# A change to a kernel

A Trainium2 kernel in raw Bass. Each change is traced through the code before it is run; then its result is given, and at the end why.

## The inputs

From the reference program:

~~~python
D_MODEL = 1024
BATCH = 1
SEQ = 512
DEPTH = 1
MEM_LEN = 256
EPS = 1e-6
NSA_HEADS = 8
NSA_KV_GROUPS = 2
NSA_HEAD_DIM = 128
CMP_BLOCK = 32
CMP_STRIDE = 16
CMP_HIDDEN = 256
SEL_BLOCK = 64
N_SELECT = 16
WINDOW = 512
Q_BLOCK = 128
ROPE_THETA = 500000.0
ROT_DIM = NSA_HEAD_DIM // 4
RET_HEADS = 4
RET_QK_DIM = 64
RET_V_DIM = 128
RET_CHUNK = 128
RET_THETA = 10000.0
MEM_HEADS = 4
MEM_HEAD_DIM = 128
NSA_WIDTH = NSA_HEADS * NSA_HEAD_DIM
RET_WIDTH = RET_HEADS * RET_V_DIM
MEM_WIDTH = MEM_HEADS * MEM_HEAD_DIM
MIX_WIDTH = NSA_WIDTH + RET_WIDTH + MEM_WIDTH
NSA_KV_WIDTH = NSA_KV_GROUPS * NSA_HEAD_DIM
IN_SPLITS = (NSA_WIDTH, 3 * 2 * NSA_KV_WIDTH, 3 * NSA_HEADS, RET_HEADS * RET_QK_DIM,
             RET_HEADS * RET_QK_DIM, RET_WIDTH, MEM_WIDTH, MIX_WIDTH)
IN_WIDTH = 6168
kernel_name = "hymba_nsa_retention_memory_layer"
_drawn_inputs = setup_inputs
def setup_inputs(seed: int = 0) -> dict:
    key = jax.random.key(seed)
    ks = jax.random.split(key, 20)
    f32 = jnp.float32
    def w(k, shape, fan_in):
        return jax.random.normal(k, shape, f32) * (fan_in ** -0.5)
    def gain(k, shape):
        return 1.0 + 0.05 * jax.random.normal(k, shape, f32)
    x = jax.random.normal(ks[0], (BATCH, SEQ, D_MODEL), f32)
    mem = jax.random.normal(ks[1], (BATCH, MEM_LEN, D_MODEL), f32)
    offsets = jax.random.randint(ks[2], (BATCH, 1), 0, 1024, dtype=jnp.int32)
    positions = (offsets + jnp.arange(SEQ, dtype=jnp.int32)[None, :]).astype(jnp.int32)
    L = DEPTH
    return {
        "x": x,
        "mem": mem,
        "positions": positions,
        "norm_pre": gain(ks[3], (L, D_MODEL)),
        "w_in": w(ks[4], (L, D_MODEL, IN_WIDTH), D_MODEL),
        "cmp_pos_k": 0.1 * jax.random.normal(ks[5], (L, CMP_BLOCK, NSA_HEAD_DIM), f32),
        "cmp_w1_k": w(ks[6], (L, CMP_BLOCK * NSA_HEAD_DIM, CMP_HIDDEN), CMP_BLOCK * NSA_HEAD_DIM),
        "cmp_w2_k": w(ks[7], (L, CMP_HIDDEN, NSA_HEAD_DIM), CMP_HIDDEN),
        "cmp_pos_v": 0.1 * jax.random.normal(ks[8], (L, CMP_BLOCK, NSA_HEAD_DIM), f32),
        "cmp_w1_v": w(ks[9], (L, CMP_BLOCK * NSA_HEAD_DIM, CMP_HIDDEN), CMP_BLOCK * NSA_HEAD_DIM),
        "cmp_w2_v": w(ks[10], (L, CMP_HIDDEN, NSA_HEAD_DIM), CMP_HIDDEN),
        "ret_gn": gain(ks[11], (L, RET_WIDTH)),
        "mem_norm": gain(ks[12], (L, D_MODEL)),
        "w_mem_kv": w(ks[13], (L, D_MODEL, 2 * MEM_WIDTH), D_MODEL),
        "w_out": w(ks[14], (L, MIX_WIDTH, D_MODEL), MIX_WIDTH),
        "norm_post": gain(ks[15], (L, D_MODEL)),
    }
def setup_inputs(seed=0):
    import zlib
    import numpy as np
    out = dict(_drawn_inputs(seed))
    spreads = {}
    factors = {'cmp_pos_k': 64.0,
     'mem_norm': 8.0,
     'cmp_w1_k': 6.692,
     'cmp_w2_k': 6.772,
     'cmp_pos_v': 8.0,
     'cmp_w1_v': 2.682,
     'ret_gn': 8.0}
    for name, (base, spread) in spreads.items():
        noise = np.random.default_rng([zlib.crc32(name.encode()), seed]).standard_normal(out[name].shape)
        drawn = base * np.exp(spread * noise) if base else spread * noise
        out[name] = __import__('jax').numpy.asarray(drawn.astype(out[name].dtype))
    for name, factor in factors.items():
        out[name] = (out[name] * factor).astype(out[name].dtype)
    return out
~~~

## The kernel

This version passes the check below. Parts that the changes do not touch are left out, as marked.

~~~python
import math
from contextlib import ExitStack
import numpy as np
import concourse.bass as bass
from concourse import mybir
F32 = mybir.dt.float32
F32R = mybir.dt.float32r
I32 = mybir.dt.int32
ACT = mybir.ActivationFunctionType
ALU = mybir.AluOpType
AX = mybir.AxisListType
P = 128
D = 1024
T = 512
MEM = 256
EPS = 1e-6
DH = 128
GROUPS, PER_GROUP = 2, 4
HEADS = GROUPS * PER_GROUP
RET_HEADS, RET_QK, RET_V = 4, 64, 128
MEM_HEADS = 4
CMP_BLOCK, CMP_STRIDE, CMP_HIDDEN = 32, 16, 256
N_CMP = (T - CMP_BLOCK) // CMP_STRIDE + 1
CMP_COLS = 32
ROT_DIM = DH // 4
NSA_THETA, RET_THETA = 500000.0, 10000.0
SCALE = DH ** -0.5
NEG = -2.0 ** 100
KT = D // P
TT = T // P
MT = MEM // P
MIX_TILES = HEADS + RET_HEADS + MEM_HEADS
NSA0, RET0, MEM0 = 0, HEADS, HEADS + RET_HEADS
VP = 4
VC = 256
GC = 3 * HEADS // VP
VW = VC + GC
SLAB = 4 * VW
RING = 4
MIX_RING = 3
LEAD = 2
KEYS = CMP_COLS + 2 * T
W1_C = 4
BLK_N = GROUPS * N_CMP
BLK_W = CMP_BLOCK * BLK_N + (P - BLK_N)
OUT_ORDER = [*range(RET0, MIX_TILES), *range(NSA0, RET0)]
C_Q, C_KV, C_G = 0, HEADS * DH, HEADS * DH + 6 * GROUPS * DH
C_RQ = C_G + 3 * HEADS
C_RK = C_RQ + RET_HEADS * RET_QK
C_RV = C_RK + RET_HEADS * RET_QK
C_MQ = C_RV + RET_HEADS * RET_V
C_GATE = C_MQ + MEM_HEADS * DH
def kv_col(branch, kv, group):
    return C_KV + ((branch * 2 + kv) * GROUPS + group) * DH
S_GPRE, S_GMEM, S_GN = 0, KT, 2 * KT
S_FREQ = S_GN + RET_HEADS
S_POS = S_FREQ + 4
S_W2 = S_POS + 2 * CMP_BLOCK
S_COLS = S_W2 + 2 * 2 * DH
def schedule():
    s = [("norm", "mem", 0)]
    for h in range(MEM_HEADS):
        s += [("slab", "memk", h), ("square", "x", h)]
    for v in range(4):
        s += [("slab", "memv", v)]
        if v < 2:
            s += [("scale", "x", 2 * v), ("scale", "x", 2 * v + 1)]
    s += [("norm", "x", 0)]
    s += [("slab", "v", 0), ("angles", "rot", 0), ("slab", "v", 1), ("tables", "rot", 0)]
    s += [("slab", "v", v) for v in range(2, 2 * VP)]
    s += [("slab", "memq", h) for h in range(MEM_HEADS)]
    beside = {1: ("retq", 0), 2: ("retq", 1), 4: ("retk", 0), 5: ("retk", 1), 7: ("kc", 0)}
    for u in range(2 * MEM_HEADS):
        s += [("mem", "att", u)] + ([("late", *beside[u])] if u in beside else [])
    s += [("mem", "flush", 0)]
    for h, (kind, n) in enumerate([("kc", 1), ("vc", 0), ("vc", 1), ("ks", 0)]):
        s += [("ret", "scores", h)]
        if h:
            s += [("ret", "values", h - 1)]
        if h > 1:
            s += [("ret", "turn", h - 2)]
        s += [("slab", kind, n)]
    s += [("ret", "values", RET_HEADS - 1), ("ret", "turn", RET_HEADS - 2)]
    s += [("sum", "k", 0), ("blocks", "k", 0), ("slab", "gate", MEM0), ("ret", "turn", RET_HEADS - 1), ("slab", "ks", 1)]
    for n, fill in enumerate([("gate", MEM0 + 1), ("kw", 0), ("gate", MEM0 + 2), None]):
        s += [("slab", "w1k", 2 * n), ("slab", "w1k", 2 * n + 1)] + ([("slab", *fill)] if fill else [])
        if n == 1:
            s += [("sum", "v", 0)]
    s += [("hidden", "k", 0), ("blocks", "v", 0), ("slab", "kw", 1), ("mlp", "k", 0)]
    for n, fill in enumerate([("gate", MEM0 + 3), ("gate", RET0), ("q", 0), None]):
# ... lines 91 to 99 left out
    s += [("slab", "gate", NSA0 + h) for h in range(HEADS - 2, HEADS)]
    s += [("slab", "out", n) for n in range(MIX_TILES)]
    return s
SCHEDULE = schedule()
SLABS = [(kind, n) for what, kind, n in SCHEDULE if what in ("slab", "late")]
LATE = {after: slab[1:] for slab, after in zip(SCHEDULE, SCHEDULE[1:]) if slab[0] == "late"}
PAIRS = GROUPS * 2 * TT
def pair_of(p):
    return p // (2 * TT), p % TT, 2 * (p // TT % 2)
def parts_of_step(kind, n, hh):
    if kind == "flush":
        return [(PAIRS - 2, 1), (PAIRS - 1, 0), (PAIRS - 1, 1)][hh]
    p, part = (n - 2, 1) if hh == 0 else (n - 1, 0)
    return (p, part) if p >= 0 else None
def blocks_of_part(p, part):
    i = pair_of(p)[1]
    cut = (i + 1) // 2
    return [-1, *range(cut)] if part == 0 else list(range(cut, i + 1))
# ... lines 118 to 137 left out
T_USED, O_USED = count_uses()
PJ_KINDS = ("memk", "memq", "retq", "retk", "kc", "vc", "ks", "kw", "q", "gate")
def slab_words(kind):
    return SLAB if kind == "v" else D
def build(nc, x, mem, positions, small, gpost, w_proj, w_val, w_mem, w_cmp, w_out, out):
    ctx = ExitStack()
    with ctx:
        at = [16512]
        def sb(name, shape, dt=F32, offset=None):
            size = 4 * int(np.prod(shape[1:]))
            if offset is None:
                offset = at[0]
                at[0] += (size + 31) // 32 * 32
            return nc.alloc_sbuf_tensor_at(name, shape, dt, offset=offset)
        def sem(name):
            return ctx.enter_context(nc.semaphore(name))
# ... lines 154 to 159 left out
        mixed_at = at[0]
        mixed = sb("mixed", [P, MIX_TILES, T])
        keys_at = at[0]
        keys_hi, keys_lo = (sb(f"keys_{p}", [P, GROUPS, KEYS], F32R) for p in ("hi", "lo"))
# ... lines 164 to 234 left out
        S_Y = MT + TT
        ps = ctx.enter_context(nc.psum_tensor("ps", [P, 8, 512], F32))
        S_, O_, PJ_, T_ = 0, 3, 4, 6
# ... lines 238 to 272 left out
        def turn_bank(kind, k):
            return ps[:, (PJ_ + k) % KT, 0:MEM] if kind == "mem" else ps[:, (2 + k) % KT, :]
        def val_bank(piece):
            return PJ_ if piece % 2 == 0 else 0
        def wait_slab_used(e, kind, n):
            e.wait_ge(slab_used, SLABS.index((kind, n)) + 1)
        def wait_t_drained(e, uses):
            e.wait_ge(t_drained[0], (uses + 1) // 2)
            if uses >= 2:
                e.wait_ge(t_drained[1], uses // 2)
        def wait_pj_all_drained(e, uses):
            e.wait_ge(pj_drained[0], (uses + 1) // 2)
            e.wait_ge(pj_drained[1], uses // 2)
        def gated_by(t):
            return [s for s in SLABS if s[0] == "gate"].index(("gate", t)) + 1
        def wait_head_out(e, t):
            if t >= MEM0:
                step = ("mem", "flush", 0) if t == MIX_TILES - 1 else ("mem", "att", 2 * (t - MEM0) + 2)
                e.wait_ge(o_drained, O_USED[step])
            elif t >= RET0:
                k = T_USED["ret", "turn", t - RET0] - 1
                e.wait_ge(t_drained[k % 2], k // 2 + 1)
            else:
                p = t // 2 * TT + TT - 1
                e.wait_ge(o_drained, O_USED[("pair", "att", p + 2) if p + 2 < PAIRS else ("pair", "flush", 0)])
        RET_PROJ = [("retq", 0), ("retq", 1), ("retk", 0), ("retk", 1)]
        Z_ORDER = [s for s in SLABS if s[0] in ("retq", "retk", "ks", "kw", "q", "gate")]
        ROT_ORDER = [s for s in SLABS if s[0] in ("kc", "ks", "kw", "q")]
        HI_ORDER = [s for s in SLABS if s[0] in ("ks", "kw", "q")]
        PJ_ORDER = [s for s in SLABS if s[0] in PJ_KINDS]
        Z_INDEX = {s: i for i, s in enumerate(Z_ORDER)}
        ROT_INDEX = {s: i for i, s in enumerate(ROT_ORDER)}
        HI_INDEX = {s: i for i, s in enumerate(HI_ORDER)}
        SPLIT_ORDER = [s for s in PJ_ORDER if s[0] in ("memk", "memq")]
        def wait_pj_drained(e, kind, n):
            j = PJ_ORDER.index((kind, n))
            e.wait_ge(pj_drained[j % 2], j // 2 + 1)
        def pj_bank(kind, n):
            return PJ_ + PJ_ORDER.index((kind, n)) % 2
        def z_key_dst(t_hi_or_lo, kind, n):
            if kind == "q":
                return (q_hi if t_hi_or_lo == "hi" else q_lo)[:, n, :]
            keys = keys_hi if t_hi_or_lo == "hi" else keys_lo
            v = keys[:, n, CMP_COLS:].rearrange("p (j b k) -> p b j k", b=2, k=P)
            return v[:, 0 if kind == "ks" else 1, :, :]
        def blocks_of(t):
            return t.rearrange("p (j k) -> p j k", k=P)
        @block.sync
        def _(sp):
            sp.dma_start(mem_nat[:, :, :], mem.rearrange("(t p) d -> p t d", p=P)).then_inc(ld_mem, 16)
            sp.dma_start(par[:, :], small).then_inc(ld_par, 16)
            src = {}
            for i, s in enumerate([s for s in SLABS if s[0] in ("memq", "retq", "retk", "kc", "vc", "ks", "kw", "q", "gate")]):
                src[s] = w_proj[i]
            for v in range(2 * VP):
                src["v", v] = w_val[v]
            for h in range(MEM_HEADS):
                src["memk", h] = w_mem[h]
                src["memv", h] = w_mem[MEM_HEADS + h]
            for n in range(8):
                src["w1k", n] = w_cmp[n]
                src["w1v", n] = w_cmp[8 + n]
            for n in range(MIX_TILES):
                src["out", n] = w_out[n]
            for n, s in enumerate(SLABS):
                if s == ("out", 0):
                    sp.wait_ge(s_full, 2 * MEM_HEADS + 2 * PAIRS)
                    sp.dma_start(x_res[:, :, :], x.rearrange("(t p) d -> p t d", p=P)).then_inc(ld_res, 16)
                    sp.dma_start(gpost_b[:, :], gpost.partition_broadcast(P)).then_inc(ld_post, 16)
                if n >= RING:
                    sp.wait_ge(slab_used, n - RING + 1)
                w = slab_words(s[0])
                sp.dma_start(slab_raw[n % RING][:, 0:w], src[s]).then_inc(slab_loaded[n % RING], 16)
                if n == RING - 1:
                    sp.dma_start(x_nat[:, :, :], x.rearrange("(t p) d -> p t d", p=P)).then_inc(ld_x, 16)
            for u in range(2 * TT):
                t, c = u // 2, slice(u % 2 * T, (u % 2 + 1) * T)
                sp.wait_ge(y_ready, u + 1)
                sp.dma_start(out[t * P:(t + 1) * P, c], y_sb[t % 2][:, c]).then_inc(y_stored[u], 16)
            for u in range(2 * TT):
                sp.wait_ge(y_stored[u], 16)
        @block.gpsimd
        def _(pool):
            count = [0]
            def link(ins):
                count[0] += 1
                ins.then_inc(pool_step, 1)
                pool.wait_ge(pool_step, count[0])
            link(pool.memset(ident[:, :], 0.0))
            pool.affine_select(out=ident[:, :], in_=ident[:, :], compare_op=ALU.not_equal, fill=1.0, base=0,
                               pattern=[[-1, P]], channel_multiplier=1).then_inc(consts_ready, 1)
            pool.memset(power[:, :], -0.5).then_inc(consts_ready, 1)
            def power_of(dst, src, ready, n, signal):
                pool.wait_ge(ready, n)
                pool.wait_ge(consts_ready, 2)
                w = src.shape[-1]
                pool.tensor_tensor(dst, src, power[:, 0:w], ALU.pow).then_inc(signal, 1)
            power_of(rstd[:, 0:MT], meansq[:, 0:MT], meansq_ready, 1, rstd_ready)
            power_of(rstd[:, 2:2 + TT], meansq[:, 2:2 + TT], meansq_ready, 2, rstd_ready)
            link(pool.memset(masks_f[:, :], 0.0))
            cw = TT * CMP_COLS
            for i in range(TT):
                m = masks_f[:, (TT - 1 - i) * CMP_COLS:(TT - i) * CMP_COLS]
                pool.affine_select(out=m, in_=m, compare_op=ALU.is_ge, fill=NEG, base=i * P - (CMP_BLOCK - 1),
                                   pattern=[[-CMP_STRIDE, CMP_COLS]], channel_multiplier=1).then_inc(consts_ready, 1)
            m = masks_f[:, cw:]
            pool.affine_select(out=m, in_=m, compare_op=ALU.is_ge, fill=NEG, base=0,
                               pattern=[[0, 2], [-1, P]], channel_multiplier=1).then_inc(consts_ready, 1)
            pool.memset(vc_hi[:, :, :].bitcast(F32), 0.0).then_inc(consts_ready, 1)
            pool.memset(vc_lo[:, :, :].bitcast(F32), 0.0).then_inc(consts_ready, 1)
            pool.wait_ge(turned_x, KT)
            pool.iota(decay_i[:, :], [[1, T]], base=0, channel_multiplier=-1).then_inc(decay_iota, 1)
            wait_slab_used(pool, "memv", 3)
            pool.memset(ret_q[:, :, :], 0.0).then_inc(decay_ready, 1)
            pool.wait_ge(decay_exp, RET_HEADS)
# ... lines 388 to 410 left out
        def _(act):
            count = [0]
            def link(ins):
                count[0] += 1
                ins.then_inc(act_step, 1)
                act.wait_ge(act_step, count[0])
            act.dma_start(posi[:, :], positions.partition_broadcast(P)).then_inc(ld_pos, 16)
            n_split = [0]
            def split():
                n = n_split[0]
                if n == len(SLABS):
                    return
                n_split[0] += 1
                act.wait_ge(slab_loaded[n % RING], 16 * (n // RING + 1))
                w = slab_words(SLABS[n][0])
                act.activation(slab_hi[n % RING][:, 0:w], slab_raw[n % RING][:, 0:w], ACT.Copy).then_inc(slab_hi_ready, 1)
            t_uses, s_uses, o_uses, z_uses, pvs = [0], [0], [0], [0], [0]
            t_marks = []
            def take_t():
                k = t_uses[0]
                t_uses[0] += 1
                act.wait_ge(t_full, k + 1)
                return k
            def turned_block(w):
                k = take_t()
                if pvs[0] >= 2:
                    act.wait_ge(pv_done, pvs[0] - 1)
                pvs[0] += 1
                act.activation(pt_hi[k % 2][:, 0:w], ps[:, T_ + k % 2, 0:w], ACT.Copy).then_inc(t_hi, 1)
            def head_out(dst, src):
                o_uses[0] += 1
                act.wait_ge(pv_done, pvs[0])
                act.activation(dst, src, ACT.Copy).then_inc(o_drained, 1)
# ... lines 444 to 452 left out
            def mem_turned(u):
                turned_block(T)
                t_marks.append(t_uses[0])
            def mem_out(u):
                h, half = u // 2, u % 2
                head_out(mixed[:, MEM0 + h, half * 2 * P:(half + 1) * 2 * P], ps[:, O_, 0:2 * P])
# ... lines 459 to 478 left out
            def pair_turned(p, part):
                for j in blocks_of_part(p, part):
                    turned_block(2 * P if j < 0 else T)
                if part == 1:
                    t_marks.append(t_uses[0])
            def pair_out(p):
                g, i, h0 = pair_of(p)
                m0 = NSA0 + PER_GROUP * g + h0
                head_out(mixed[:, m0:m0 + 2, i * P:(i + 1) * P], ps[:, O_, 0:2 * P].rearrange("p (h q) -> p h q", h=2))
# ... lines 488 to 498 left out
            def take_z():
                k = z_uses[0]
                z_uses[0] += 1
                if k >= 2:
                    act.wait_ge(z_done, k - 1)
                return z[k % 2]
            def project(kind, n):
                if kind in ("memk", "memq"):
                    wait_slab_used(act, kind, n)
                    src, dst = ps[:, pj_bank(kind, n), :], mq_hi[:, n, :]
                    if kind == "memk":
                        src, dst = src[:, 0:MEM], mk_hi[:, n, :]
                    act.activation(dst, src, ACT.Copy).then_inc(pj_hi, 1)
                elif kind == "memv" and n == 3:
                    wait_slab_used(act, "memv", 3)
                    act.activation(mv_hi[:, :, :], ps[:, S_:S_ + 2, :], ACT.Copy).then_inc(memv_hi, 1)
                elif kind == "v" and n % 2:
                    piece = n // 2
                    bank = val_bank(piece)
                    wait_slab_used(act, "v", n)
                    src = ps[:, bank:bank + 4, :]
                    if piece < 2:
                        act.activation(v_hi[:, :, piece * VC:(piece + 1) * VC], src[:, :, 0:VC], ACT.Copy).then_inc(val_copied, 1)
                    else:
                        act.activation(ret_v[:, :, (piece - 2) * VC:(piece - 1) * VC], src[:, :, 0:VC], ACT.Copy).then_inc(val_copied, 1)
                    if piece:
                        act.wait_ge(val_drained, piece)
                    act.activation(gate_t[:, :, :], src[:, :, VC:VW], ACT.Tanh, scale=0.5).then_inc(val_tanh, 1)
                elif kind in ("retq", "retk"):
                    wait_slab_used(act, kind, n)
                    t = take_z()
                    for b in range(4):
                        act.activation(t[32 * b:32 * b + 32, :], ps[32 * (b ^ 1):32 * (b ^ 1) + 32, pj_bank(kind, n), :],
                                       ACT.Copy).then_inc(ret_swapped, 1)
                elif kind in ("kc", "vc", "ks", "kw", "q"):
                    wait_slab_used(act, kind, n)
                    if kind in ("kc", "vc"):
                        dst = z_cmp[:, (2 if kind == "vc" else 0) + n, :]
                    else:
                        dst = take_z()[:, :]
                    j = PJ_ORDER.index((kind, n))
                    act.activation(dst, ps[:, PJ_ + j % 2, :], ACT.Copy).then_inc(pj_drained[j % 2], 1)
                    finish_rot()
                    if kind != "vc":
                        pending.append((kind, n))
                elif kind == "gate":
                    finish_rot()
                    wait_slab_used(act, kind, n)
                    t = take_z()
                    act.activation(t[:, :], ps[:, pj_bank(kind, n), :], ACT.Tanh, scale=0.5).then_inc(gate_tanh, 1)
            def late_split(*step):
                if step in LATE:
                    split()
            def late_project(*step):
                if step in LATE:
                    project(*LATE[step])
            def mixed_hi(n):
                if n >= MIX_RING:
                    act.wait_ge(slab_used, SLABS.index(("out", 0)) + n - MIX_RING + 1)
                t = OUT_ORDER[n]
                act.wait_ge(z_done, Z_INDEX["gate", t] + 1)
                act.activation(mix_hi[n % MIX_RING][:, :], mixed[:, t, :], ACT.Copy).then_inc(mix_hi_ready, 1)
            for what, kind, n in SCHEDULE:
                if what == "norm":
                    gain = S_GMEM if kind == "mem" else S_GPRE
                    hi = m_hi if kind == "mem" else h_hi
                    if kind == "mem":
                        act.wait_ge(ld_mem, 16)
                        act.activation(square[:, :], mem_nat[:, 0, :], ACT.Square,
                                       accum_out=sumsq[:, 0:1]).then_inc(squares_done, 1)
                        for _ in range(LEAD):
                            split()
                        act.wait_ge(ld_par, 16)
                    for k in range(KT):
                        src = turn_bank(kind, k)
                        act.wait_ge(turned_mem if kind == "mem" else turned_x, k + 1)
                        act.activation(hi[:, k, :], src, ACT.Copy,
                                       scale=par[:, gain + k:gain + k + 1]).then_inc(mem_hi if kind == "mem" else x_hi, 1)
                    if kind == "x":
                        act.wait_ge(decay_iota, 1)
                        for h in range(RET_HEADS):
                            act.activation(decay[:, h, :], decay_i[:, :], ACT.Exp,
                                           scale=math.log1p(-(2.0 ** (-5 - h)))).then_inc(decay_exp, 1)
                elif what == "square":
                    if n % 2 == 0:
                        act.wait_ge(ld_x, 16)
                        act.wait_ge(squares_done, 1 + n // 2)
                        act.activation(square[:, :], x_nat[:, n, :], ACT.Square,
                                       accum_out=sumsq[:, 2 + n:3 + n]).then_inc(squares_done, 1)
                elif what == "tables":
                    act.wait_ge(consts_ready, 2 + TT + 1)
                    act.activation(ident_r[:, :], ident[:, :], ACT.Copy).then_inc(rounded_ready, 1)
                    act.activation(masks[:, :], masks_f[:, :], ACT.Copy).then_inc(rounded_ready, 1)
                    act.wait_ge(angles_ready, 1)
                    for b in range(4):
                        act.activation(ret_rot[32 * b:32 * b + 32, 0, :], ang[0:32, :], ACT.Sin).then_inc(rot_ready, 1)
                        act.activation(ret_rot[32 * b:32 * b + 32, 1, :], ang[32:64, :], ACT.Sin,
                                       scale=1.0 if b % 2 else -1.0).then_inc(rot_ready, 1)
                    for v in range(2):
                        act.activation(nsa_rot[0:32, v, :], ang[64 + 32 * v:96 + 32 * v, :], ACT.Sin).then_inc(rot_ready, 1)
                elif what == "slab":
                    split()
                    if kind != "out":
                        project(kind, n)
                    elif n + LEAD < MIX_TILES:
                        mixed_hi(n + LEAD)
                elif what == "mem" and kind == "att":
                    if n:
                        mem_turned(n - 1)
                    late_split(what, kind, n)
                    mem_exps(n)
                    late_project(what, kind, n)
                    if n:
                        mem_out(n - 1)
                elif what == "mem":
                    mem_turned(2 * MEM_HEADS - 1)
                    late_split(what, kind, n)
                    late_project(what, kind, n)
                    mem_out(2 * MEM_HEADS - 1)
                    t_marks.clear()
                elif what == "rot":
                    finish_rot()
                elif (what, kind) == ("ret", "scores"):
                    t_uses[0] += TT
                elif (what, kind) == ("ret", "values"):
                    o_uses[0] += 1
                elif (what, kind) == ("ret", "turn"):
                    k = take_t()
                    act.activation(mixed[:, RET0 + n, :], ps[:, T_ + k % 2, :], ACT.Copy,
                                   scale=par[:, S_GN + n:S_GN + n + 1]).then_inc(t_drained[k % 2], 1)
                elif what == "blocks":
                    i = 0 if kind == "k" else 1
                    act.wait_ge(blk_sum, i + 1)
                    if i:
                        wait_slab_used(act, "w1k", 7)
                    act.activation(blk_hi[:, :], blk[:, :], ACT.Copy).then_inc(blk_hi_ready, 1)
                elif what == "hidden":
                    i = 0 if kind == "k" else 1
                    o_uses[0] += 1
                    wait_slab_used(act, "w1" + kind, 7)
                    if i:
                        act.wait_ge(t_full, t_uses[0])
                    act.activation(hid[0:BLK_N, 0, :], ps[0:BLK_N, O_, 0:CMP_HIDDEN], ACT.Copy).then_inc(o_drained, 1)
                    act.wait_ge(o_drained, o_uses[0])
                    act.activation(hid[0:BLK_N, 1, :], hid[0:BLK_N, 0, :], ACT.Square).then_inc(hid_sq, 1)
                    act.wait_ge(hid_poly, i + 1)
                    act.activation(hid[0:BLK_N, 3, :], hid[0:BLK_N, 2, :], ACT.Tanh,
                                   scale=math.sqrt(2.0 / math.pi)).then_inc(hid_tanh, 1)
                elif what == "mlp":
                    k = take_t()
                    act.activation(hid_t[:, :, :], ps[:, T_ + k % 2, 0:2 * P].rearrange("p (c r) -> p c r", c=2)[:, :, 0:BLK_N],
                                   ACT.Copy, scale=0.5).then_inc(t_drained[k % 2], 1)
                    k = take_t()
                    if kind == "k":
                        act.activation(keys_hi[:, :, 0:N_CMP], ps[:, T_ + k % 2, 0:BLK_N].rearrange("p (g n) -> p g n", g=2),
                                       ACT.Copy).then_inc(t_hi, 1)
                    else:
                        act.activation(vc_hi[0:N_CMP, :, :], ps[0:N_CMP, T_ + k % 2, 0:2 * P].rearrange("p (g n) -> p g n", g=2),
                                       ACT.Copy).then_inc(t_hi, 1)
                elif what == "pair" and kind == "att":
                    for hh in range(2):
                        pp = parts_of_step(kind, n, hh)
                        if pp:
                            pair_turned(*pp)
                        if hh == 0:
                            late_split(what, kind, n)
                            late_project(what, kind, n)
                        head_exps(n, hh)
                        if pp and pp[1]:
                            pair_out(pp[0])
                elif what == "pair":
                    for hh in range(3):
                        pp = parts_of_step(kind, n, hh)
                        pair_turned(*pp)
                        if pp[1]:
                            pair_out(pp[0])
                    for m in range(LEAD):
                        mixed_hi(m)
            for u in range(2 * TT):
                act.wait_ge(y_full, u + 1)
                if u:
                    act.wait_ge(y_squared, u)
                act.activation(y_sq[:, :], ps[:, u, :], ACT.Square,
                               accum_out=sumsq[:, S_Y + u:S_Y + u + 1]).then_inc(y_squared, 1)
        @block.vector
        def _(dve):
            count = [0]
            def link(ins):
                count[0] += 1
                ins.then_inc(dve_step, 1)
                dve.wait_ge(dve_step, count[0])
            n_split = [0]
            def split():
                n = n_split[0]
                if n == len(SLABS):
                    return
                n_split[0] += 1
                dve.wait_ge(slab_hi_ready, n + 1)
                w = slab_words(SLABS[n][0])
                dve.tensor_tensor(slab_lo[n % RING][:, 0:w], slab_raw[n % RING][:, 0:w],
                                  slab_hi[n % RING][:, 0:w].bitcast(F32), ALU.subtract).then_inc(slab_lo_ready, 1)
            t_uses, t_his, s_uses, z_uses = [0], [0], [0], [0]
            def take_t_hi():
                k = t_uses[0]
                t_uses[0] += 1
                t_his[0] += 1
                dve.wait_ge(t_hi, t_his[0])
                return k
            def turned_block(w):
                k = take_t_hi()
                dve.tensor_tensor(pt_lo[k % 2][:, 0:w], ps[:, T_ + k % 2, 0:w], pt_hi[k % 2][:, 0:w].bitcast(F32),
                                  ALU.subtract).then_inc(t_drained[k % 2], 1)
            def row_norms(r0, nr, part, squares):
                dve.wait_ge(squares_done, squares)
                dve.tensor_scalar(meansq[:, r0:r0 + nr], sumsq[:, r0:r0 + nr], 1.0 / D, EPS, ALU.mult,
                                  ALU.add).then_inc(meansq_ready, 1)
                dve.wait_ge(rstd_ready, part)
            def scale_row(nat, r0, r):
                dve.tensor_scalar(nat[:, r, :], nat[:, r, :], rstd[:, r0 + r:r0 + r + 1], None, ALU.mult).then_inc(normed, 1)
            def mem_front(u):
                s_uses[0] += 1
                dve.wait_ge(s_full, s_uses[0])
                link(dve.tensor_reduce(smax[:, u % 2, 0:2], ps[:, S_, :].rearrange("p (q k) -> p q k", q=2), AX.X, ALU.max))
                dve.tensor_scalar(nbias[:, u % 2, 0:2], smax[:, u % 2, 0:2], -SCALE, None, ALU.mult).then_inc(bias_ready, 1)
            def mem_back(u):
                dve.wait_ge(s_drained, s_uses[0])
                link(dve.reciprocal(coef[:, u % 2, 0:2], ssum[:, u % 2, 0:2]))
                for qt in range(2):
                    ins = dve.tensor_scalar(mprob[u % 2][:, qt, :], mprob[u % 2][:, qt, :], coef[:, u % 2, qt:qt + 1],
                                            None, ALU.mult)
                ins.then_inc(prob_ready, 1)
# ... lines 730 to 816 left out
                        if kind == "kc":
                            src = z_cmp[0:32, n, :]
                        else:
                            src = z[z_uses[0] % 2][0:32, :]
                            z_uses[0] += 1
                        dve.stream_shuffle(swp[:, :], src, [(i + 16) % 32 for i in range(32)]).then_inc(rot_swapped, 1)
                    finish_rot()
                    if kind != "vc":
                        pending.append((kind, n))
                elif kind == "gate":
                    finish_rot()
                    t = z[z_uses[0] % 2]
                    z_uses[0] += 1
                    j = PJ_ORDER.index((kind, n))
                    dve.wait_ge(gate_tanh, gated_by(n))
                    dve.scalar_tensor_tensor(t[:, :], t[:, :], 1.0, ps[:, PJ_ + j % 2, :], ALU.add, ALU.mult).then_inc(pj_drained[j % 2], 1)
                    dve.wait_ge(pj_drained[j % 2], j // 2 + 1)
                    wait_head_out(dve, n)
                    dve.scalar_tensor_tensor(mixed[:, n, :], t[:, :], 0.5, mixed[:, n, :], ALU.mult, ALU.mult).then_inc(z_done, 1)
            def late_split(*step):
                if step in LATE:
                    split()
            def late_project(*step):
                if step in LATE:
                    project(*LATE[step])
            def mixed_lo(n):
                t = OUT_ORDER[n]
                dve.wait_ge(mix_hi_ready, n + 1)
                dve.tensor_tensor(mix_lo[n % MIX_RING][:, :], mixed[:, t, :], mix_hi[n % MIX_RING][:, :].bitcast(F32),
                                  ALU.subtract).then_inc(mix_ready, 1)
            for what, kind, n in SCHEDULE:
                if what == "norm":
                    gain = S_GMEM if kind == "mem" else S_GPRE
                    hi, lo = (m_hi, m_lo) if kind == "mem" else (h_hi, h_lo)
                    if kind == "mem":
                        dve.wait_ge(ld_mem, 16)
                        link(dve.scalar_tensor_tensor(square_v[:, :], mem_nat[:, 1, :], 1.0, mem_nat[:, 1, :], ALU.mult,
                                                      ALU.mult, accum_out=sumsq[:, 1:2]))
                        row_norms(0, MT, 1, 1)
                        for r in range(MT):
                            scale_row(mem_nat, 0, r)
                        split()
                        dve.wait_ge(ld_par, 16)
                    for k in range(KT):
                        dve.wait_ge(mem_hi if kind == "mem" else x_hi, k + 1)
                        dve.scalar_tensor_tensor(lo[:, k, :], turn_bank(kind, k), par[:, gain + k:gain + k + 1],
                                                 hi[:, k, :].bitcast(F32), ALU.mult,
                                                 ALU.subtract).then_inc(mem_lo if kind == "mem" else x_lo, 1)
                    if kind == "mem":
                        split()
                elif what == "square":
                    if n % 2:
                        dve.wait_ge(ld_x, 16)
                        link(dve.scalar_tensor_tensor(square_v[:, :], x_nat[:, n, :], 1.0, x_nat[:, n, :], ALU.mult,
                                                      ALU.mult, accum_out=sumsq[:, 2 + n:3 + n]))
                elif what == "scale":
                    if n == 0:
                        row_norms(2, TT, 2, 1 + TT // 2)
                    scale_row(x_nat, 2, n)
                elif what == "angles":
                    dve.wait_ge(ld_pos, 16)
                    link(dve.tensor_copy(posf[:, :], posi[:, :]))
                    dve.wait_ge(ld_par, 16)
                    link(dve.tensor_scalar(ang[:, :], posf[:, :], par[:, S_FREQ:S_FREQ + 1], None, ALU.mult))
                    magic = 12582912.0
                    link(dve.tensor_scalar(turns[:, :], ang[:, :], 1.0 / (2 * math.pi), par[:, S_FREQ + 1:S_FREQ + 2],
                                           ALU.mult, ALU.add))
                    link(dve.tensor_scalar(turns[:, :], turns[:, :], magic, None, ALU.add))
                    link(dve.tensor_scalar(turns[:, :], turns[:, :], magic, None, ALU.subtract))
                    c1 = 6.28125
                    c2 = float(np.float32(round((2 * math.pi - c1) * 2 ** 19) / 2 ** 19))
                    for c in (c1, c2, 2 * math.pi - c1 - c2):
                        link(dve.scalar_tensor_tensor(ang[:, :], turns[:, :], -c, ang[:, :], ALU.mult, ALU.add))
                    link(dve.tensor_scalar(ang[:, :], ang[:, :], par[:, S_FREQ + 2:S_FREQ + 3], None, ALU.add))
                    dve.tensor_scalar(ang[:, :], ang[:, :], 3.1415925, -3.1415925, ALU.min, ALU.max).then_inc(angles_ready, 1)
                elif what == "slab":
                    split()
                    if kind != "out":
                        project(kind, n)
                    elif n + LEAD < MIX_TILES:
                        mixed_lo(n + LEAD)
                elif what == "mem" and kind == "att":
                    if n:
                        turned_block(T)
                    mem_front(n)
                    late_split(what, kind, n)
                    mem_back(n)
                    late_project(what, kind, n)
                elif what == "mem":
                    turned_block(T)
                    late_split(what, kind, n)
                    late_project(what, kind, n)
                elif what == "rot":
                    finish_rot()
                elif (what, kind) == ("ret", "scores"):
                    if n == 0:
                        dve.wait_ge(decay_ready, 1 + RET_HEADS)
                    off = 0
                    if n >= 2:
                        dve.wait_ge(ret_full, n - 1)
                    for j in range(TT):
                        k = t_uses[0]
                        t_uses[0] += 1
                        w = T - P * j
                        dve.wait_ge(t_full, k + 1)
                        dve.scalar_tensor_tensor(inner[n % 2][:, off:off + w], ps[:, T_ + k % 2, 0:w], RET_QK ** -0.5,
                                                 decay[:, n, 0:w], ALU.mult, ALU.mult).then_inc(t_drained[k % 2], 1)
                        off += w
                elif (what, kind) == ("ret", "values"):
                    dve.wait_ge(ret_full, n + 1)
                    for i in range(TT):
                        ins = dve.bn_stats(bn[:, i, :], ps[:, O_, i * P:(i + 1) * P])
                    link(ins)
                    for i in range(TT):
                        ins = dve.bn_aggr(mv[:, i, :], bn[:, i, :])
                    link(ins)
                    dve.tensor_scalar(meansq[:, 6:6 + TT], mv[:, :, 1], EPS, None, ALU.add).then_inc(ret_var, 1)
                    dve.wait_ge(ret_rstd, n + 1)
                    if n >= 2:
                        dve.wait_ge(t_full, T_USED["ret", "turn", n - 2])
                    for i in range(TT):
                        ins = dve.tensor_scalar(ret_n[n % 2][:, i, :], ps[:, O_, i * P:(i + 1) * P], mv[:, i, 0:1],
                                                rstd[:, 6 + i:7 + i], ALU.subtract, ALU.mult)
                    ins.then_inc(o_drained, 1)
                elif (what, kind) == ("ret", "turn"):
                    t_uses[0] += 1
                elif what == "sum":
                    i = 0 if kind == "k" else 1
                    if i == 0:
                        dve.wait_ge(rot_turned, 2)
# ... lines 947 to 953 left out
                    bv = blk[:, 0:CMP_BLOCK * BLK_N].rearrange("p (c g n) -> p c g n", g=GROUPS, n=N_CMP)
                    for g in range(GROUPS):
                        zc = z_cmp[:, 2 * i + g, :].rearrange("p (n s) -> p s n", s=CMP_STRIDE)
                        for half in range(2):
                            c = slice(half * CMP_STRIDE, (half + 1) * CMP_STRIDE)
                            ins = dve.tensor_tensor(bv[:, c, g, :], zc[:, :, half:half + N_CMP],
                                                    pos[:, c].unsqueeze(2).to_broadcast([P, CMP_STRIDE, N_CMP]), ALU.add)
                    ins.then_inc(blk_sum, 1)
                elif what == "blocks":
                    i = 0 if kind == "k" else 1
                    dve.wait_ge(blk_hi_ready, i + 1)
                    dve.tensor_tensor(blk_lo[:, :], blk[:, :], blk_hi[:, :].bitcast(F32), ALU.subtract).then_inc(blk_ready, 1)
                elif what == "hidden":
                    i = 0 if kind == "k" else 1
                    dve.wait_ge(hid_sq, i + 1)
                    a = hid[0:BLK_N, 2, :]
                    link(dve.tensor_scalar(a, hid[0:BLK_N, 1, :], 0.044715, 1.0, ALU.mult, ALU.add))
                    dve.tensor_tensor(a, a, hid[0:BLK_N, 0, :], ALU.mult).then_inc(hid_poly, 1)
                    dve.wait_ge(hid_tanh, i + 1)
                    dve.scalar_tensor_tensor(hid[0:BLK_N, 3, :], hid[0:BLK_N, 3, :], 1.0, hid[0:BLK_N, 0, :], ALU.add,
                                             ALU.mult).then_inc(hid_ready, 1)
                elif what == "mlp":
                    t_uses[0] += 1
                    k = take_t_hi()
                    if kind == "k":
                        dve.memset(keys_hi[:, :, N_CMP:CMP_COLS].bitcast(F32), 0.0)
                        dve.memset(keys_lo[:, :, N_CMP:CMP_COLS].bitcast(F32), 0.0)
                        dve.tensor_tensor(keys_lo[:, :, 0:N_CMP], ps[:, T_ + k % 2, 0:BLK_N].rearrange("p (g n) -> p g n", g=2),
                                          keys_hi[:, :, 0:N_CMP].bitcast(F32), ALU.subtract).then_inc(t_drained[k % 2], 1)
                    else:
                        dve.tensor_tensor(vc_lo[0:N_CMP, :, :], ps[0:N_CMP, T_ + k % 2, 0:2 * P].rearrange("p (g n) -> p g n", g=2),
                                          vc_hi[0:N_CMP, :, :].bitcast(F32), ALU.subtract).then_inc(t_drained[k % 2], 1)
                elif what == "pair" and kind == "att":
                    for hh in range(2):
                        pp = parts_of_step(kind, n, hh)
                        widths = [2 * P if j < 0 else T for j in blocks_of_part(*pp)] if pp else []
                        for w in widths[:2]:
                            turned_block(w)
                        head_front(n, hh)
                        for w in widths[2:]:
                            turned_block(w)
                        if hh == 0:
                            late_split(what, kind, n)
                            late_project(what, kind, n)
                        head_back(n, hh)
                elif what == "pair":
                    for hh in range(3):
                        for j in blocks_of_part(*parts_of_step(kind, n, hh)):
                            turned_block(2 * P if j < 0 else T)
                    for m in range(LEAD):
                        mixed_lo(m)
            dve.wait_ge(ld_res, 16)
            dve.wait_ge(ld_post, 16)
            for t in range(TT):
                m = meansq[:, 10 + t:11 + t]
                dve.wait_ge(y_squared, 2 * t + 2)
                link(dve.tensor_tensor(m, sumsq[:, S_Y + 2 * t:S_Y + 2 * t + 1], sumsq[:, S_Y + 2 * t + 1:S_Y + 2 * t + 2], ALU.add))
                dve.tensor_scalar(m, m, 1.0 / D, EPS, ALU.mult, ALU.add).then_inc(y_meansq, 1)
                dve.wait_ge(y_rstd, t + 1)
                for half in range(2):
                    c = slice(half * T, (half + 1) * T)
                    y = y_sb[t % 2][:, c]
                    if t >= 2:
                        dve.wait_ge(y_stored[2 * (t - 2) + half], 16)
                    link(dve.scalar_tensor_tensor(y, ps[:, 2 * t + half, :], rstd[:, 10 + t:11 + t], gpost_b[:, c], ALU.mult, ALU.mult))
                    dve.tensor_tensor(y, y, x_res[:, t, c], ALU.add).then_inc(y_ready, 1)
        @block.tensor
        def _(pe):
            t_uses, s_uses, o_uses, slabs, pts = [0], [0], [0], [0], [0]
            def take_t():
                k = t_uses[0]
                t_uses[0] += 1
                if k >= 2:
                    pe.wait_ge(t_drained[k % 2], k // 2)
                return k
            def product(dst, w, m, first=True, last=True):
                pe.matmul(dst, w[0], m[0], start=first, stop=False)
                pe.matmul(dst, w[0], m[1], start=False, stop=False)
                return pe.matmul(dst, w[1], m[0], start=False, stop=last)
            def turn_blocks(blocks):
                k = take_t()
                for c, src in enumerate(blocks):
                    ins = pe.transpose(ps[:, T_ + k % 2, c * P:(c + 1) * P], src, ident[:, :])
                ins.then_inc(t_full, 1)
                return k
            def o_bank():
                if o_uses[0]:
                    pe.wait_ge(o_drained, o_uses[0])
                o_uses[0] += 1
            def wait_turned(k):
                pe.wait_ge(t_drained[k % 2], k // 2 + 1)
            def mem_scores(u):
                h, half = u // 2, u % 2
                if s_uses[0]:
                    pe.wait_ge(s_drained, s_uses[0])
                s_uses[0] += 1
                for qt in range(2):
                    c = slice((2 * half + qt) * P, (2 * half + qt + 1) * P)
                    ins = product(ps[:, S_, qt * MEM:(qt + 1) * MEM], (mq_hi[:, h, c], mq_lo[:, h, c]),
                                  (mk_hi[:, h, :], mk_lo[:, h, :]))
                ins.then_inc(s_full, 1)
            def mem_turn(u):
                pe.wait_ge(prob_ready, u + 1)
                return turn_blocks([mprob[u % 2][:, qt, kt * P:(kt + 1) * P] for kt in range(MT) for qt in range(2)])
# ... lines 1058 to 1092 left out
            def turn_pair_block(p, j):
                pr = prob[p % 2]
                if j < 0:
                    return turn_blocks([pr[:, hh, 0:P] for hh in range(2)])
                c = CMP_COLS + 2 * P * j
                return turn_blocks([pr[:, hh, c + b * P:c + (b + 1) * P] for b in range(2) for hh in range(2)])
# ... lines 1099 to 1138 left out
            def finish_slab():
                for _ in (running.pop() if running else project(*SLABS[slabs[0]])):
                    pass
                slabs[0] += 1
            def project(kind, n):
                s = slabs[0]
                pe.wait_ge(slab_lo_ready, s + 1)
                hi, lo = slab_hi[s % RING], slab_lo[s % RING]
                if kind in PJ_KINDS:
                    j = PJ_ORDER.index((kind, n))
                    if j >= 2:
                        pe.wait_ge(pj_drained[j % 2], j // 2)
                    if j in (4, 5):
                        pe.wait_ge(val_drained, VP - 1)
                    mh, ml, w = (m_hi, m_lo, MEM) if kind == "memk" else (h_hi, h_lo, T)
                    for k in range(KT):
                        c = slice(k * P, (k + 1) * P)
                        if kind == "memk" and n < 2:
                            pe.wait_ge(mem_lo, max(k, n) + 1)
                        ins = product(ps[:, PJ_ + j % 2, 0:w], (hi[:, c], lo[:, c]), (mh[:, k, :], ml[:, k, :]),
                                      k == 0, k == KT - 1)
                        if k < KT - 1:
                            yield True
                elif kind == "memv":
                    if n == 0:
                        pe.wait_ge(mem_lo, KT)
                    for kk in range(2):
                        c = slice(kk * T, (kk + 1) * T)
                        for t in range(MT):
                            r = slice(t * P, (t + 1) * P)
                            k = 2 * n + kk
                            ins = product(ps[:, S_ + t, :], (m_hi[:, k, r], m_lo[:, k, r]), (hi[:, c], lo[:, c]),
                                          k == 0, k == KT - 1)
                elif kind == "v":
                    piece, half = n // 2, n % 2
                    if half == 0:
                        if piece == 0:
                            pe.wait_ge(x_lo, 6)
                        elif piece >= 2:
                            pe.wait_ge(val_drained, piece - 1)
                    elif piece == 0:
                        pe.wait_ge(x_lo, KT)
                    bank = val_bank(piece)
                    for t in range(TT):
                        r = slice(t * P, (t + 1) * P)
                        for kk in range(4):
                            k = 4 * half + kk
                            c = slice(kk * VW, (kk + 1) * VW)
                            ins = product(ps[:, bank + t, 0:VW], (h_hi[:, k, r], h_lo[:, k, r]), (hi[:, c], lo[:, c]),
                                          k == 0, k == KT - 1)
                elif kind in ("w1k", "w1v"):
                    if n == 0:
                        o_bank()
                        pe.wait_ge(blk_ready, 1 if kind == "w1k" else 2)
                    for cc in range(W1_C):
                        c = W1_C * n + cc
                        b = slice(c * BLK_N, c * BLK_N + P)
                        m = slice(cc * CMP_HIDDEN, (cc + 1) * CMP_HIDDEN)
                        ins = product(ps[:, O_, 0:CMP_HIDDEN], (blk_hi[:, b], blk_lo[:, b]), (hi[:, m], lo[:, m]),
                                      c == 0, c == CMP_BLOCK - 1)
                ins.then_inc(slab_used, 1)
            def out_products(n, t, half, s):
                hi, lo = slab_hi[s % RING], slab_lo[s % RING]
                r = slice(t * P, (t + 1) * P)
                c = slice(half * T, (half + 1) * T)
                return product(ps[:, 2 * t + half, :], (mix_hi[n % MIX_RING][:, r], mix_lo[n % MIX_RING][:, r]),
                               (hi[:, c], lo[:, c]), n == 0, n == MIX_TILES - 1)
            for what, kind, n in SCHEDULE:
                if what == "norm":
# ... lines 1208 to 1290 left out
            s0 = slabs[0]
            by_slab = MIX_TILES - MIX_RING
            pe.wait_ge(s_drained, s_uses[0])
            pe.wait_ge(o_drained, o_uses[0])
# ... lines 1295 to 1305 left out
            for t in range(TT):
                for n in range(by_slab, MIX_TILES):
                    if t == 0:
                        pe.wait_ge(slab_lo_ready, s0 + n + 1)
                        pe.wait_ge(mix_ready, n + 1)
                    for half in range(2):
                        ins = out_products(n, t, half, s0 + n)
                        if n == MIX_TILES - 1:
                            ins.then_inc(y_full, 1)
def frequencies():
# ... lines 1316 to 1322 left out
def column_slabs(w, starts):
    v = w.reshape(KT, P, -1)
    return np.stack([v[:, :, c:c + P].transpose(1, 0, 2).reshape(P, D) for c in starts])
def kernel(x, mem, positions, norm_pre, w_in, cmp_pos_k, cmp_w1_k, cmp_w2_k, cmp_pos_v, cmp_w1_v, cmp_w2_v,
# ... lines 1327 to 1356 left out
    args = [nc.dram_tensor(k, a.shape, mybir.dt.from_np(a.dtype), kind="ExternalInput").ap() for k, a in arrays.items()]
    out = nc.dram_tensor("y_out", (T, D), F32, kind="ExternalOutput").ap()
# ... lines 1359 to 1362 left out
~~~

## The check

Each version is built for the chip and then run in the instruction-level simulator with its race detector on. The run must end, and the outputs must be finite and agree with the reference within bounds. A version can fail by a data race, a semaphore race, a deadlock, NaN or inf, wrong values, a read of memory that it has not written, or a refusal by the build. The simulator fills memory that was never written with NaN and refuses most reads of bytes that still belong to an earlier tile.

## Change 1, to the kernel above

~~~diff
--- before.py
+++ after.py
@@ -38,7 +38,8 @@
 SLAB = 4 * VW
 RING = 4
 MIX_RING = 3
-LEAD = 2
+LEAD = 3
+MIX_LEAD = 2
 KEYS = CMP_COLS + 2 * T
 W1_C = 4
 BLK_N = GROUPS * N_CMP
@@ -600,8 +601,8 @@
                     split()
                     if kind != "out":
                         project(kind, n)
-                    elif n + LEAD < MIX_TILES:
-                        mixed_hi(n + LEAD)
+                    elif n + MIX_LEAD < MIX_TILES:
+                        mixed_hi(n + MIX_LEAD)
                 elif what == "mem" and kind == "att":
                     if n:
                         mem_turned(n - 1)
@@ -672,7 +673,7 @@
                         pair_turned(*pp)
                         if pp[1]:
                             pair_out(pp[0])
-                    for m in range(LEAD):
+                    for m in range(MIX_LEAD):
                         mixed_hi(m)
             for u in range(2 * TT):
                 act.wait_ge(y_full, u + 1)
@@ -893,8 +894,8 @@
                     split()
                     if kind != "out":
                         project(kind, n)
-                    elif n + LEAD < MIX_TILES:
-                        mixed_lo(n + LEAD)
+                    elif n + MIX_LEAD < MIX_TILES:
+                        mixed_lo(n + MIX_LEAD)
                 elif what == "mem" and kind == "att":
                     if n:
                         turned_block(T)
@@ -1000,7 +1001,7 @@
                     for hh in range(3):
                         for j in blocks_of_part(*parts_of_step(kind, n, hh)):
                             turned_block(2 * P if j < 0 else T)
-                    for m in range(LEAD):
+                    for m in range(MIX_LEAD):
                         mixed_lo(m)
             dve.wait_ge(ld_res, 16)
             dve.wait_ge(ld_post, 16)
~~~

### Trace

1. The hunks in order.
- Constants: `LEAD` goes 2 → 3 and `MIX_LEAD = 2` is new; `RING = 4` and `MIX_RING = 3` stay.
- ACT, slab step: `mixed_hi(n + MIX_LEAD)`, same value as before (mix_hi ring of 3, `mix_hi_ready`).
- ACT, pair flush: `range(MIX_LEAD)`, same value.
- DVE, slab step and pair flush: `mixed_lo` with `MIX_LEAD`, same value.
- Unchanged text with a new meaning: ACT's `for _ in range(LEAD): split()` in the mem norm. It touches slab_raw, slab_hi, `slab_loaded[0..3]` and `slab_hi_ready`.

2. Mixed ring. Flush does mixes 0 and 1, and out step n does n+2 up to 15 (n=13). DVE matches. `MIX_LEAD` is a module constant defined before `build`. All 16 tiles are covered as before.

3. Split counts. ACT splits slabs 0, 1, 2 in the mem norm, then one per slab or late step, so at the step of slab s it splits s+3. DVE has two literal `split()` calls in its mem norm, so it stays at s+2. Does the mismatch break anything? DVE waits `slab_hi_ready >= n + 1`, and ACT is further ahead, so that wait is met earlier. At the end ACT runs out one step sooner through `if n == len(SLABS): return`. Both split every slab once.

4. Could ACT overwrite slab_hi[n % 4] while slab n-4 is in use? ACT waits `slab_loaded[n % RING] >= 16 * (n // RING + 1)`. SP issues that load after `slab_used >= n - RING + 1` = n-3, so PE has finished slabs 0..n-4. PE's slab n-4 came after `slab_lo_ready >= n-3`, so DVE's reads are done too. For n=4: slab_used 1, slot 0 free. For n=7: slab_used 4, slot 3 free. The DMA completion count of 16 means all data has landed, as the Trainium skill's DMA page says. No race.

5. Does the longer lead close a cycle early on? At step s ACT now waits for slab s+3, hence `slab_used >= s`, meaning PE finished slab s-1.
- s=0: load of slab 3 has no slab_used wait.
- s=1: slab 4 needs slab_used 1, PE's memk 0. That needs mem_lo, which DVE makes from ACT's mem_hi, all already issued in the norm step. Its lo half is DVE's first or second split. Met.
- s=4 (memv 0): needs memk 3, which ACT's own `project` already waited for.
- s=5: needs memv 0, fed by mem_lo 8. Met.
- s=9 (v 1): needs v 0, which needs `x_lo` 6. Both engines have passed the x norm by then. Met.
- w1k 1: needs w1k 0, which needs `blk_ready` 1 and o_drained. ACT's "blocks" step and the DVE retention values come earlier in order. Met on the printed lines.
PE's own dispatch of these steps is left out, but these slabs precede ACT's point in the same schedule.

6. Late slabs. ACT at a step (att, n) does turned work, then `late_split`, then the exps and `late_project` (the exps first in the mem steps, `late_project` first in the pair steps). For an ordinary slab s+3 this needs slab s-1, whose projection ACT has waited for in its earlier `late_project`. No cycle with `slab_used` alone.

7. SP has one more wait, at a single slab: `if s == ("out", 0): sp.wait_ge(s_full, 2 * MEM_HEADS + 2 * PAIRS)`. PAIRS = 2·2·4 = 16, so the value is 8 + 32 = 40, every score product of the memory and pair attention. Call the index of out 0 N0. Which ACT step now waits for out 0? With lead 3 it is slab N0-3; before it was N0-2. The printed tail of `schedule` is `[("slab", "gate", NSA0 + h) for h in range(HEADS - 2, HEADS)]` and then the out slabs, so gates 6 and 7 are N0-2 and N0-1. The old lead put that split at gate 6, in this two-gate tail. The new one puts it at whatever slab precedes gate 6.

8. Where is slab N0-3? Lines 91 to 99 hold the pair part of the schedule and are left out. The printed evidence: ACT's and DVE's ("pair","att") branches call `late_split` and `late_project`, so slabs do ride inside the pair steps. NSA gates 0..5 are not in the two-gate tail. Gate 5 waits for p = 2·4+3 = 11, whose output comes out at ("pair","att",13), so gates 4 and 5 can be placed beside att 14 or 15. The ("pair","flush") branch has no late split. The likely place is inside the attention, though an unseen plain slab after the flush would remove the problem.

9. Follow the case at the latest possible late position, att 15. ACT does `pair_turned` for hh=0, then `late_split`: `act.wait_ge(slab_loaded[N0 % 4], ...)` for out 0. SP is stopped at `s_full >= 40`. What are the values? Uses issued so far are 8 + 2·15 = 38, plus (15, 0) = 39. The fortieth is (15, 1).

10. Can PE issue the fortieth without ACT? The scores occupy S_ = 0 up to O_ = 3, banks 0..2. The last query tile needs up to KEYS = 32 + 1024 = 1056 words, which takes three banks of 512, so there is no second score buffer. `mem_scores` shows the discipline: `pe.wait_ge(s_drained, s_uses[0])`; `head_scores` is left out, but the same banks need (15, 0) drained first. Draining (15, 0) is `head_exps(15, 0)`, which stands after `late_split` in ACT's program.

11. The cycle is: ACT waits for slab_loaded of out 0; SP waits for s_full 40; PE waits for the drain of score use 39; ACT would do that drain after its wait. An earlier att step only leaves more scores missing. DVE does not break it: its `head_front` only produces maxima for ACT's exps. Engine queues are in order, and a wait on ACT's sequencer holds everything behind it.

12. The output phase: at out step n ACT splits out n+3, needing slab_used N0+n. `mixed_hi(n+2)` waits for the same value, N0+n-3+2+1. For n=12 it needs outs 0..11 used. Nothing new there.

13. Weighing: no race or stale read follows from the wider lead, and slot reuse is closed by SP's `slab_used` wait. The one dangerous place is the `s_full` wait at out 0, moved one slab earlier than the two-gate tail allows. If slab N0-3 sits inside the pair attention, as the late machinery suggests, the stop is certain on every schedule. The forecast is a deadlock; the remaining doubt is the unseen schedule lines.

Verdict before the run: it deadlocks (chance of passing: 9 in 100).

### Result

The version deadlocked.

~~~text
DeadlockException: Deadlock detected!
simulate(): machine quiescent with 35 timeline(s) still parked — deadlock:
  core 0 I-1286: parked on SemWait { wait: SyncWait { sync_type: semaphore, id: 106, ant_name: Some("slab_loaded0"), wait_mode: sem_ge_imm, wait_value: Some(304), wait_reg: None }, receive_overhead_ns: 8 }
  core 0 I-2627: parked on SemWait { wait: SyncWait { sync_type: semaphore, id: 169, ant_name: Some("gate_tanh"), wait_mode: sem_ge_imm, wait_value: Some(14), wait_reg: None }, receive_overhead_ns: 7 }
  core 0 I-292: parked on SemWait { wait: SyncWait { sync_type: semaphore, id: 145, ant_name: Some("s_full"), wait_mode: sem_ge_imm, wait_value: Some(40), wait_reg: None }, receive_overhead_ns: 0 }
  core 0 I-501: parked on SemWait { wait: SyncWait { sync_type: semaphore, id: 174, ant_name: Some("y_meansq"), wait_mode: sem_ge_imm, wait_value: Some(1), wait_reg: None }, receive_overhead_ns: 8 }
  core 0 I-5736: parked on SemWait { wait: SyncWait { sync_type: semaphore, id: 146, ant_name: Some("s_drained"), wait_mode: sem_ge_imm, wait_value: Some(39), wait_reg: None }, receive_overhead_ns: 29 }
[cut]
~~~

## Trying a fix

Steps 7 to 11 found it: `slab_loaded0` at 304 is ACT's split of slab 72, out 0; SP is parked at `s_full` 40, PE at `s_drained` 39. Out 0's load must precede that wait; out 1 is split at gate 6, behind the attention.

~~~diff
--- before.py
+++ after.py
@@ -337,5 +337,5 @@
                 src["out", n] = w_out[n]
             for n, s in enumerate(SLABS):
-                if s == ("out", 0):
+                if s == ("out", 1):
                     sp.wait_ge(s_full, 2 * MEM_HEADS + 2 * PAIRS)
                     sp.dma_start(x_res[:, :, :], x.rearrange("(t p) d -> p t d", p=P)).then_inc(ld_res, 16)
~~~

Out 0 then needs only `slab_used` 69, which ACT's earlier projection already met, so ACT reaches its exps and the fortieth score. Out 1 takes out 0's old place at gate 6. The `x_res` and `gpost_b` loads keep their `s_full` guard and only move later, and slot reuse keeps `slab_used`. The left-out output lines could still hide a second stop, but the later ring waits count through. Chance of passing: 92 in 100.

The patched version passed the check.

The run confirms the cure: the program ends with correct outputs, though the patched version was not run on a chip. The wider lead stays whole and the `s_full` guard still precedes both loads. What is given up is their place ahead of out 0's load. That gate 6 stands behind the attention, and that ACT's earlier projection had met `slab_used` 69, rested on left-out schedule lines; the pass agrees with both.

## Why change 1 failed

The rule comes from the code: a load must not wait for work that needs, directly or through another engine, what its consumer does only after waiting for that load. Here the work is PE's fortieth score, and it needs ACT's drain of the thirty-ninth. The passing kernel had the same SP wait. Its lead of 2 put ACT's split of out 0 at gate 6, in the two-gate tail, where the wait could be met. A chip would hang too, since these are the program's own semaphore waits; not run there.

The trace in hindsight. The forecast was right, and by the real cause: steps 7 to 11 decided it. Step 8 placed slab N0-3 by inference from left-out schedule lines. The result bears it out: the fourteenth of 16 gates is the third from the end, and the parked score count fits att 15. Step 10 took the single score buffer from bank arithmetic with `head_scores` unseen, and PE's park supports it. Step 1 is loose in a detail that decides nothing: the loop's three splits wait on `slab_loaded[0..2]`, and slot 3 is first waited for at the first slab step. Step 6 also leaned on unseen slab placement; the patched version's pass shows no cycle there.

To carry over. When the lead of a prefetching consumer grows, find every extra wait in the producer's load loop, and check that the consumer's new wait point still comes after every step of its own that the work awaited by the producer needs.
